# A change to a kernel

A Trainium2 kernel in raw Bass. Each change is traced through the code before it is run; then its result is given, and at the end why.

## The inputs

From the reference program:

~~~python
D_MODEL = 1024
BATCH = 1
SEQ = 512
DEPTH = 2
GRID_W = 64
CTX_LEN = 256
HEAD_DIM = 64
N_HEADS_TOTAL = D_MODEL // HEAD_DIM
A_HEADS = N_HEADS_TOTAL // 2
A_KV_HEADS = A_HEADS // 4
A_REP = A_HEADS // A_KV_HEADS
B_HEADS = N_HEADS_TOTAL // 4
C_HEADS = N_HEADS_TOTAL // 4
DIFF_DIM = HEAD_DIM // 2
WIN_H_MAX = 8
WIN_W = 16
Q_BLOCK = 128
FFN_DIM = ((8 * D_MODEL // 3 + 127) // 128) * 128
ROPE_THETA = 10000.0
EPS = 1e-6
IN_SIZES = (A_HEADS * HEAD_DIM, A_KV_HEADS * HEAD_DIM, A_KV_HEADS * HEAD_DIM,
            B_HEADS * HEAD_DIM, B_HEADS * HEAD_DIM, B_HEADS * HEAD_DIM,
            C_HEADS * HEAD_DIM, C_HEADS * HEAD_DIM, C_HEADS * HEAD_DIM)
IN_COLS = A_HEADS * HEAD_DIM + 2 * A_KV_HEADS * HEAD_DIM + 3 * B_HEADS * HEAD_DIM + 3 * C_HEADS * HEAD_DIM
CHUNK = 64
QBLOCK = 128
MIX_WIDTH = D_MODEL
CONV_WIDTH = MIX_WIDTH // 4
CONV_K = 3
ATT_WIDTH = (MIX_WIDTH - CONV_WIDTH) // 2
DSA_HEADS = ATT_WIDTH // HEAD_DIM
ROPE_DIM = HEAD_DIM // 4
def setup_inputs(seed=0):
    out = dict(first_inputs(seed))
    for name, value in second_inputs(seed + 1).items():
        if name != "x":
            out[name + "_2"] = value
    return out
def setup_inputs(seed=0):
    import zlib
    import numpy as np
    out = dict(_drawn_inputs(seed))
    spreads = {}
    factors = {'b_ada': 3.048,
     'g_norm1': 8.0,
     'gq_a': 8.0,
     'gk_a': 8.0,
     'gq_b': 8.0,
     'gk_b': 8.0,
     'rpb_b': 8.0,
     'gq_c': 8.0,
     'gk_c': 8.0,
     'lambda_q1': 8.0,
     'lambda_k1': 8.0,
     'lambda_q2': 8.0,
     'lambda_k2': 6.825,
     'g_subln': 21.672,
     'g_norm2': 8.0,
     'conv_b': 8.0,
     'rel_bias_2': 3.241}
    for name, (base, spread) in spreads.items():
        noise = np.random.default_rng([zlib.crc32(name.encode()), seed]).standard_normal(out[name].shape)
        drawn = base * np.exp(spread * noise) if base else spread * noise
        out[name] = __import__('jax').numpy.asarray(drawn.astype(out[name].dtype))
    for name, factor in factors.items():
        out[name] = (out[name] * factor).astype(out[name].dtype)
    return out
~~~

## The kernel

This version passes the check below. Parts that the changes do not touch are left out, as marked.

~~~python
import math
from contextlib import ExitStack
import numpy as np
import concourse.bass as bass
from concourse import mybir
F32 = mybir.dt.float32
F32R = mybir.dt.float32r
I32 = mybir.dt.int32
ALU = mybir.AluOpType
ACT = mybir.ActivationFunctionType
AX = mybir.AxisListType
P = 128
D = 1024
KT = D // P
SEQ = 512
CTX = 256
MEM = 256
DEPTH = 2
GRID_W = 64
HEAD = 64
# ... lines 21 to 23 left out
FT = FFN // P
# ... lines 25 to 116 left out
            add(("mix_in", l), "w_in_2", l, 0, KT, tile["pieces"])
# ... lines 118 to 125 left out
        for step in ffn_steps(GROUPS_2, 1):
# ... lines 127 to 148 left out
GROUPS_2 = [(0, 8), (8, 8), (16, 8), (24, 8)]
# ... lines 150 to 181 left out
    before = [m for m in range(j) if m % 2 == j % 2 and ("blk" in tiles[m] or is_value(tiles[m]))]
# ... lines 183 to 194 left out
CHUNKS, IDS = weight_chunks()
# ... lines 196 to 208 left out
def build(nc, A, out, counts):
# ... lines 210 to 215 left out
    def mark(name, key, by=1):
        totals[name] = totals.get(name, 0) + by
        assert (name, key) not in marked, (name, key)
        marked.add((name, key))
        counts[name, key] = totals[name]
        return sems[name], by
    def at(name, key):
        if strict:
            return sems[name], counts[name, key]
        return sems[name], counts.get((name, key), 1)
    marked = set()
    strict = bool(counts)
    with ctx:
        def sb(name, shape, dt=F32, where=ctx):
            return where.enter_context(nc.sbuf_tensor(name, shape, dt))
        sb("align", [P, 96])
        XT = sb("x_t", [P, KT, SEQ])
        CT = sb("ctx_t", [P, KT, CTX])
        HH = sb("h_hi", [P, KT, SEQ], F32R)
# ... lines 235 to 241 left out
        PACK = sb("const_sb", [P, 8 * P + 64 + 2 + 6 + 1])
# ... lines 243 to 250 left out
        EPSC = sb("eps_cols", [P, 4])
# ... lines 252 to 259 left out
        TOK = sb("tok_stats", [P, 11, 4])
        WARM = sb("table_warm", [P, 16])
        PS = ctx.enter_context(nc.psum_tensor("psum", [P, 8, 512], F32))
        IDENT, FLIP, BLK64, BLK32, PAIR, HALF_D, HALF_I, CAUSAL = (PACK[:, i * P:(i + 1) * P] for i in range(8))
# ... lines 264 to 314 left out
        DMASK = sb("sel_mask", [P, 4, SEQ], where=ph)
# ... lines 316 to 319 left out
        ROPE2 = sb("rope_2", [P, 4, SEQ], where=ph)
        BNS = sb("slice_stats", [P, 4, KT, 6], where=ph)
        TOKMV = sb("mean_var", [P, 4, 2], where=ph)
# ... lines 323 to 334 left out
        OUTS = sb("out_nat", [P, 4, D], where=ph)
# ... lines 336 to 342 left out
        for name in ("w_hi", "w_lo", "w_used", "consts_in", "lam_in", "rows_in", "first_rows_in", "gains_in", "x_in", "ctx_in", "mem_in",
                     "bias_in", "rel_in", "rope_in", "tab_in", "bias2_in", "pad_written", "rel_written", "rel_flipped", "zeroed", "x_ready", "first_turned", "first_used", "ada_rows", "ada_turned", "ada_taken", "v_turned", "mem_hi_made", "mem_lo_made", "turned", "turned_taken", "param_step", "param_act",
                     "ada_done", "sq_ready", "sum_step", "stat_done", "tok_step", "tok_var", "tok_std", "tok_rstd", "tok_mean", "rstd_spread", "mean_spread",
                     "ln_turned", "ln_stat", "norm_step", "norm_mid", "h_hi", "h_lo", "h_lo_pool",
                     "lin_done", "raw_copied", "raw_squared", "v_copied", "blk_done", "blk_std", "qk_step",
                     "rot_done", "rope_step", "scores_done", "bias_step", "neg_max", "exp_done", "mix_step", "sum_recip", "recip_turned", "recip_copied",
# ... lines 349 to 356 stand in the diff
                     "conv_b": A["conv_b"].rearrange("l (r p) -> (l r) p", p=P),
                     "conv_w_2": A["conv_w_2"].rearrange("l t (r p) -> (l t r) p", p=P),
                     "c": A["c"].rearrange("b (r p) -> (b r) p", p=P),
                     "c_ctx": A["c_ctx"].rearrange("(r p) -> r p", p=P)}
        FIRST_ROWS = ("c", "c_ctx", "b_ada", "g_norm1", "g_norm2")
        def row_pieces(name):
            c0, n = PCOL[name]
            view = ROW_VIEWS[name] if name in ROW_VIEWS else A[name].rearrange("l (r p) -> (l r) p", p=P)
# ... lines 365 to 373 left out
        def _(sp):
            def rest_of_rows():
                for name in PCOL:
                    if name not in FIRST_ROWS + ("gains",):
                        for a, to, view in row_pieces(name):
                            sp.dma_start(to, view).then_inc(*mark("rows_in", (name, a), 16))
                for i, name in enumerate(("lambda_q1", "lambda_k1", "lambda_q2", "lambda_k2")):
                    for l in range(DEPTH):
                        sp.dma_start(LAMV[:, l, i, :], A[name][l:l + 1, :].broadcast_to([P, 32])).then_inc(
# ... lines 383 to 385 left out
            for i in range(4):
                if i == 3:
                    sp.wait_ge(*at("turned", "first_rows"))
                    rest_of_rows()
                w = A["w_ada"][0, :, i * 4 * P:(i + 1) * 4 * P].rearrange("(k p) n -> p k n", p=P)
                sp.dma_start(WA[:, i, :, :], w).then_inc(*mark(f"ada_in{i}", "first", 16))
            def table(l, n):
                if n == 0:
                    if l == 0:
                        sp.wait_ge(*at("first_used", ADA_FIRST - 1))
                    else:
                        sp.wait_ge(*at("h_hi", (("n1", "c", l), 0)))
                if n < 4:
                    sp.dma_start(ROPE[:, n, :], A["const_rope"][:, n, :]).then_inc(*mark("rope_in", (l, n), 16))
                    return
                if (l, n) == (0, 4):
                    sp.wait_ge(*at("pad_written", "rpb"))
# ... lines 403 to 410 left out
            for c, (name, layer, k0, nk, pieces) in enumerate(CHUNKS):
                if c - 1 in tables:
                    table(*tables[c - 1])
                if c == rel[6]:
                    sp.wait_ge(*at("zeroed", "rows"))
                    sp.dma_start(RELR[:, 127:127 + REL_SIZE], A["rel_reversed"].rearrange("l h r -> (l h) r")).then_inc(
                        *mark("rel_in", "last", 16))
                if c == rel[20]:
                    sp.wait_ge(*at("zeroed", "rel"))
                    sp.dma_start(REL_PAD[:, :], RELR[:, :]).then_inc(*mark("rel_written", "last", 16))
                if c >= NRAW:
                    sp.wait_ge(*at("w_used" if CHUNKS[c - NRAW][0] == "w_ada" else "w_lo", c - NRAW))
                if name == "w_out":
                    src = pieces[0][2]
                    w = A[name][layer, :, src:src + P]
                    for half in range(2):
                        sp.dma_start(RAW[64 * half:64 * half + 64, c % NRAW, 0:4, :],
                                     w[256 * half:256 * half + 256, :].rearrange("(k p) n -> p k n", p=64)).then_inc(
                                         *mark(f"w_loaded{c % NRAW}", (c, half), 16))
                    sp.dma_start(RAW[:, c % NRAW, 4:KT, :], w[512:D, :].rearrange("(k p) n -> p k n", p=P)).then_inc(
                        *mark(f"w_loaded{c % NRAW}", c, 16))
                    continue
                if name == "w_ada":
                    src = pieces[0][2]
                    w = A[name][layer, k0 * P:(k0 + nk) * P, src:src + 4 * P].rearrange("(k p) n -> p k n", p=P)
                    sp.dma_start(wide(RAW[:, c % NRAW]), w).then_inc(*mark(f"w_loaded{c % NRAW}", c, 16))
                    continue
                for n, (dst, width, src) in enumerate(pieces):
                    w = A[name][layer, k0 * P:(k0 + nk) * P, src:src + width].rearrange("(k p) n -> p k n", p=P)
# ... lines 440 to 450 stand in the diff
        def tok(S):
            return TOK[:, RMS.index(S), 0:TOKENS[S[1]] // P]
        LN_MEAN, LN_VAR, LN_STD, LN_SHIFT = (TOK[:, len(RMS) + i, :] for i in range(4))
# ... lines 454 to 461 left out
        def ln_bank(S):
            return 0 if S[0] == "ln3" else 4
        def ln_stat_bank(S, k):
            return ln_bank(S) + 1 + 2 * (k % 2)
        def lo_on_pool(S, k):
            return S[0] in ("ln2", "ln3") and k % 4 != 3
# ... lines 468 to 654 left out
        def _(pool):
# ... lines 656 to 663 left out
            def short_conv(l):
                for m in range(2):
                    cb, cc, ch = (QK2[:, 13 + 2 * i + m, :] for i in range(3))
                    tap_of = QK2[:, 4, :]
                    for i in range(3):
                        pool.wait_ge(*at("raw_copied", (("mix_in", l), 8 + 2 * i + m)))
                    own("cv_step", (l, m, "u"), nc.gpsimd.tensor_tensor(cc, cc, ch, ALU.mult))
                    own("cv_step", (l, m, 2), nc.gpsimd.tensor_scalar(ch, cc, prm("conv_w_2", l * 6 + 4 + m), None, ALU.mult))
                    pool.wait_ge(*at("idx_relu", (l, len(INDEX_STEPS) - 1)))
                    for back, tap in ((1, 1), (2, 0)):
                        own("cv_step", (l, m, tap, "scaled"), nc.gpsimd.tensor_scalar(
                            tap_of, cc, prm("conv_w_2", l * 6 + 2 * tap + m), None, ALU.mult))
                        own("cv_step", (l, m, tap), nc.gpsimd.tensor_tensor(ch[:, back:SEQ], ch[:, back:SEQ],
                                                                          tap_of[:, 0:SEQ - back], ALU.add))
                    own("cv_step", (l, m, "y"), nc.gpsimd.tensor_tensor(ch, ch, cb, ALU.mult))
            for c, (name, _, _, nk, _) in enumerate(CHUNKS):
                if c in norms:
                    S = norms[c]
                    for k in range(KT):
                        if lo_on_pool(S, k):
                            pool.wait_ge(*at("x_ready", (S, k)))
                            nc.gpsimd.tensor_tensor(HL[:, k, :], XT[:, k, :], HH[:, k, :].bitcast(F32),
                                                    ALU.subtract).then_inc(*mark("h_lo_pool", (S, k)))
                for l in range(DEPTH):
# ... lines 688 to 691 left out
                pool.wait_ge(*at("w_hi", c))
                step = 2 if name in ("w_in", "w_in_2") else 4 if c in IDS["ffn", "c", 0] and nk == KT else nk
                for k in range(0, nk, step):
# ... lines 695 to 700 stand in the diff
                for k in range(nk):
                    if k == 4 and amid is not None:
                        amid()
                    if ready is not None:
                        pe.wait_ge(*ready(k))
                    if normed is not None:
                        pe.wait_ge(*at("h_lo_pool" if lo_on_pool(normed, k) else "h_lo", (normed, k)))
                    for n, (a, b) in enumerate(((0, 0), (0, 1), (1, 0))):
# ... lines 709 to 720 left out
            def first_tiles(cs, T, normed):
                ws = [weights(c) for c in cs[:2]]
                for k in range(KT):
                    pe.wait_ge(*at("h_hi", (normed, k)))
# ... lines 725 to 728 left out
                    pe.wait_ge(*at("h_lo_pool" if lo_on_pool(normed, k) else "h_lo", (normed, k)))
# ... lines 730 to 744 left out
            def keep_busy(n, bank):
                for _ in range(n):
                    pe.matmul(PS[:, bank, :], IDENT, PACK[:, 0:4 * P], start=True, stop=True)
# ... lines 748 to 770 left out
            def spread(S):
                pe.wait_ge(*at("tok_rstd", S))
                tok_rows(7, tok(S)).then_inc(*mark("rstd_spread", S))
                if S != ("n1", "c", 0):
                    keep_busy(2, 6 if S[0] == "n1" else 3)
            def ln_turn(ln, S, first, k):
# ... lines 777 to 782 stand in the diff
            def aux_bank_free(S, tiles, j):
                p = aux_before(tiles, j)
                if p is not None:
                    pe.wait_ge(*at("v_copied" if is_value(tiles[p]) else "blk_std", (S, p)))
            def turn_values(S, j, T):
                for t in range(T // P):
                    m = pe.transpose(PS[:, 4 + j % 2, t * P:(t + 1) * P], SQ[j % 2][:, t * P:(t + 1) * P], IDENT)
                m.then_inc(*mark("v_turned", (S, j)))
            def ada_product(bank, w, nk, done, j, last):
                for k in range(nk):
                    g = 32 * (k + done) % P
                    m = pe.matmul(PS[g:g + 2, bank, :], SILU[:, j + k, :], w(k), start=j + k < 4, stop=j + k >= last - 4)
# ... lines 795 to 848 left out
            def out_ready(att):
# ... lines 850 to 1025 left out
            def layer_norm(S, R, first, mem_tiles=None):
                b = ln_bank(S)
                if mem_tiles is not None:
                    mem_tiles([0], lambda: ln_turn(S, R, first, KT - 1))
                    mem_tiles([1])
                else:
                    keep_busy(1, b)
                    ln_turn(S, R, first, KT - 1)
                    keep_busy(3, b)
                pe.wait_ge(*at("tok_rstd", S))
                tok_rows(b + 2, LN_STD).then_inc(*mark("rstd_spread", S))
                pe.wait_ge(*at("tok_mean", S))
# ... lines 1038 to 1044 stand in the diff
                ada_turn(FIRST_ROW, lambda n: PS[:, 4, 8 * b + 2 * n:8 * b + 2 * n + 2]).then_inc(*mark("first_turned", b))
            pe.wait_ge(*at("consts_in", "pack"))
            pe.wait_ge(*at("first_rows_in", "last"))
            pe.wait_ge(*at("zeroed", "prows"))
            pe.transpose(PS[:, 3, 0:P], PROWS[:, 0, :], IDENT)
            pe.transpose(PS[:, 3, P:2 * P], PROWS[:, PCOL["c"][0] // P, :], IDENT).then_inc(*mark("turned", "first_rows"))
# ... lines 1051 to 1053 left out
            def first_block(b):
                pe.wait_ge(*at(f"ada_in{b}", "first"))
# ... lines 1056 to 1070 left out
            def late_params():
                pe.wait_ge(*at("rows_in", "rel_const"))
                pe.wait_ge(*at("gains_in", "last"))
# ... lines 1074 to 1076 left out
            for l in range(DEPTH):
# ... lines 1078 to 1099 left out
                def turn_mem():
                    pe.wait_ge(*at("mem_in", "last"))
# ... lines 1102 to 1108 left out
            for l in range(DEPTH):
                def logits(step, half):
# ... lines 1111 to 1118 left out
                    for n in index_logits(step, half):
                        t, h = INDEX_STEPS[n]
                        if n == 0:
                            pe.wait_ge(*at("rope_step", (("mix_in", l), 2, "sum")))
                            pe.wait_ge(*at("v_copied", (("mix_in", l), 3)))
# ... lines 1124 to 1132 left out
                project(("mix_in", l), mixer_tiles(), IDS["mix_in", l], SEQ, {0: HALF_D, 2: HALF_I},
                        ("ln3", l - 1) if l else None, logits, None if l else lambda k: at("h_lo", ("x", k)))
                att = attention_plan_2(l)
                S, n = ("mix_in", l), len(mixer_tiles())
# ... lines 1137 to 1158 left out
                    tile_t(IDS["mem_q", l][n], PS[:, lin_bank(n), 0:SEQ], H, SEQ, normed=None if n else ("ln1", l))
                att = attention_plan_3(l)
                attend(att, before=[at("raw_copied", (("mem_q", l), KT - 1))], before_turn=[at("v_copied", (kv, 2 * KT - 1))])
# ... lines 1162 to 1175 stand in the diff
                nk = CHUNKS[c][3]
                act.wait_ge(*at(f"w_loaded{c % NRAW}", c))
                if c >= NSPLIT:
                    act.wait_ge(*at("w_used", c - NSPLIT))
                nc.scalar.activation(WH[:, c % NSPLIT, 0:nk, :], RAW[:, c % NRAW, 0:nk, :], ACT.Copy).then_inc(
                    *mark("w_hi", c))
            def gain_rows():
                for l in range(DEPTH):
                    for i, name in enumerate(GAINS):
                        c = PCOL["gains"][0] + l * len(GAINS) + i
                        w = A[name].shape[1]
                        to = PROWS[c % P:c % P + 1, c // P, :].rearrange("p (r w) -> p r w", w=w)
                        act.dma_start(to, A[name][l:l + 1, :].unsqueeze(1).broadcast_to([1, P // w, w])).then_inc(
                            *mark("gains_in", "last" if (l, i) == (DEPTH - 1, len(GAINS) - 1) else (name, l), 16))
# ... lines 1190 to 1206 left out
            def rms_std(S):
                act.wait_ge(*at("stat_done", S))
                nc.scalar.activation(tok(S), rms_sums(S), ACT.Sqrt, bias=EPSC[:, 0:1]).then_inc(
                    *mark("tok_std", S))
            def norm(S, T, bias, first):
                split_beside_norm(first)
                for k in range(KT):
                    act.wait_ge(*at("norm_mid", (S, k)))
                    nc.scalar.activation(HH[:, k, 0:T], TMP[k % 2][:, 0:T], ACT.Identity, bias=bias(k)).then_inc(
                        *mark("h_hi", (S, k)))
            def project(S, tiles, cs, T, dst, off, beside=lambda i, half: None):
                n = len(tiles)
                for i in range(n + 1):
                    beside(i - 1, 0)
                    if i < n:
# ... lines 1222 to 1234 left out
                        nc.scalar.activation(to, ps, ACT.Copy, scale=t.get("scale", 1.0)).then_inc(
                            *mark("raw_copied", (S, i)))
                    j = i - 1
                    if 0 <= j < n and "blk" in tiles[j]:
# ... lines 1239 to 1241 left out
                        nc.scalar.activation(TMP[j % 2][:, 0:T], PS[:, 4 + j % 2, 0:T], ACT.Sqrt,
                                             bias=EPSC[:, 0:1], scale=1.0 / (64, 32)[tiles[j]["blk"]]).then_inc(
# ... lines 1244 to 1273 left out
            def attend(att, beside=None):
# ... lines 1275 to 1287 left out
                for i in range(len(steps) + 5):
                    if S[0] == "att2" and CONV_AT <= i < CONV_AT + 2:
                        m = i - CONV_AT
                        act.wait_ge(*at("cv_step", (S[1], m, "y")))
                        nc.scalar.activation(HH[:, m, :], QK2[:, 17 + m, :], ACT.Copy).then_inc(*mark("cv_hi", (S[1], m)))
                    for block in ada_last(S, i - 1):
# ... lines 1294 to 1296 left out
                        nc.scalar.activation(AROW[:, :], PS[:, 7, :], ACT.Copy).then_inc(*mark("ada_rows", block))
# ... lines 1298 to 1317 left out
                    for o in spread_at(att, i):
                        act.wait_ge(*at("sub_taken", (S, groups[o]["bank"])))
                        nc.scalar.activation(sub_stats(att, o), sub_stats(att, o), ACT.Sqrt, bias=EPSC[:, 0:1],
                                             scale=1.0 / HEAD).then_inc(*mark("sub_std", (S, o)))
# ... lines 1322 to 1324 left out
                    if o is not None:
# ... lines 1326 to 1332 left out
                        nc.scalar.activation(recip_rows(att, n), PS[:, turn_bank(b), 0:n], ACT.Copy).then_inc(
                            *mark("recip_copied", (S, b)))
                    o = att["ends"].get(i - 2)
                    if o is not None:
# ... lines 1337 to 1339 left out
                        else:
                            nc.scalar.activation(att_out(att, o, HH), att_scaled(att), ACT.Copy).then_inc(
                                *mark("o_hi", (S, o)))
                    for o in spread_at(att, i - 1):
                        act.wait_ge(*at("sub_normed", (S, groups[o]["spread_bank"])))
                        nc.scalar.activation(att_out(att, o, HH), diff_out(att, o), ACT.Copy).then_inc(
# ... lines 1346 to 1348 left out
                if beside is not None:
                    for i in range(len(steps) + 5, len(steps) + 7):
                        beside(i)
# ... lines 1352 to 1357 stand in the diff
                downs = {}
                steps = ffn_steps(groups, parts)
                for n, step in enumerate(steps):
# ... lines 1361 to 1366 left out
                def hidden_hi(q):
# ... lines 1368 to 1371 left out
                    nc.scalar.activation(GH[:, g % 2, j, 0:T], mid(MG, q, T), ACT.Copy).then_inc(
                        *mark("hid_hi", (S, q)))
                up = 0
                for n, step in enumerate(steps):
                    split_ahead(cs[n])
                    if step[0] == "down":
                        if S == ("ffn", "x", DEPTH - 1) and step[1] == 1 and 2 <= step[2] < 6:
# ... lines 1379 to 1384 stand in the diff
                    if q >= mids(T):
                        act.wait_ge(*at("hid_lo", (S, q - mids(T))))
                    if parts == 2:
                        i = part * FT + q
                        nc.scalar.activation(mid((MU, MG)[part], q, T), PS[:, lin_bank(up), 0:T], ACT.Identity,
                                             bias=prm("conv_b", l * 2 * FT + i),
                                             scale=prm("conv_w", l * 6 * FT + 2 * FT + i)).then_inc(
# ... lines 1392 to 1409 left out
            def layer_norm(S, cs=None, evict=None, first=None):
                if first is not None:
                    split_beside_norm(first)
                if cs is not None:
                    split_ahead(cs[0])
                    split_ahead(cs[1])
                act.wait_ge(*at("tok_var", S))
                nc.scalar.activation(LN_STD, TOKMV[:, :, 1], ACT.Sqrt, bias=EPSC[:, 1:2]).then_inc(*mark("tok_std", S))
                if cs is not None:
                    evict(0)
                name = S[0]
                for k in range(KT):
                    if cs is not None:
                        split_ahead(cs[k + 2])
# ... lines 1424 to 1432 stand in the diff
            act.wait_ge(*at("zeroed", "prows"))
            pieces = [piece for name in FIRST_ROWS for piece in row_pieces(name)]
            for n, (a, to, view) in enumerate(pieces):
                act.dma_start(to, view).then_inc(*mark("first_rows_in", "last" if n == len(pieces) - 1 else a, 16))
            for i in range(6):
                src = A["x"][0, i * P:(i + 1) * P, :] if i < 4 else A["ctx"][0, (i - 4) * P:(i - 3) * P, :]
                act.dma_start(XN[:, i, :], src).then_inc(*mark("x_in" if i < 4 else "ctx_in", i, 16))
            act.wait_ge(*at("zeroed", "rpb"))
            act.dma_start(RPBR[:, 48:79], A["rpb_b"].rearrange("l h a b -> (l h a) b")).then_inc(*mark("bias_in", "rpb", 16))
# ... lines 1442 to 1447 left out
            def first_row(b):
# ... lines 1449 to 1451 left out
                nc.scalar.activation(FIRST_ROW, PS[:, 4 + b, :], ACT.Copy).then_inc(*mark("ada_rows", (0, b)))
# ... lines 1453 to 1469 left out
            for l in range(DEPTH):
                for s in ("c", "x"):
# ... lines 1472 to 1474 left out
                    if (s, l) == ("c", 0):
                        act.wait_ge(*at("bias_in", "rpb"))
                        act.dma_start(RPB_PAD, RPBR[:, :].unsqueeze(1).broadcast_to([120, 64, P])).then_inc(
# ... lines 1478 to 1489 left out
                for s in streams(l):
                    norm(("n2", s, l), TOKENS[s], lambda k: MOD[:, l, 24 + k, int(s == "c"):int(s == "c") + 1],
                         IDS["ffn", s, l][0])
                    if l == DEPTH - 1:
                        act.wait_ge(*at("h_lo", (("n2", s, l), KT - 1)))
                        for i in range(2):
                            act.dma_start(MEMN[:, i, :], A["mem_2"][0, i * P:(i + 1) * P, :]).then_inc(
                                *mark("mem_in", "last" if i else 0, 16))
                        act.dma_start(POSI, A["positions_2"][0:1, :].broadcast_to([P, SEQ])).then_inc(
# ... lines 1499 to 1501 left out
            for l in range(DEPTH):
                if l == 0:
                    act.wait_ge(*at("rel_written", "last"))
# ... lines 1505 to 1514 left out
                project(("mix_in", l), mixer_tiles(), IDS["mix_in", l], SEQ, QK2, 0, beside)
                attend(attention_plan_2(l))
                kv = ("mem_kv", l)
                act.wait_ge(*at("cv_lo", (l, 1)))
                nc.scalar.activation(MH[:, :, :], CT[:, :, :], ACT.Copy).then_inc(*mark("mem_hi_made", l))
                out_proj(("mix_out", l), IDS["mix_out", l], SEQ, XT, ln=("ln1", l))
                def evict(n):
# ... lines 1522 to 1524 left out
                    nc.scalar.activation(MK[:, n, :] if n < KT else SQ[n % 2][:, 0:MEM], PS[:, lin_bank(n), 0:MEM],
                                         ACT.Copy).then_inc(*mark("raw_copied", (kv, n)))
                layer_norm(("ln1", l), IDS[kv], evict)
# ... lines 1528 to 1531 left out
                for n in range(KT):
                    split_ahead(IDS["mem_q", l][n])
                    act.wait_ge(*at("w_used", IDS["mem_q", l][n]))
                    nc.scalar.activation(MQ[:, n, :], PS[:, lin_bank(n), :], ACT.Copy, scale=1.0 / 16).then_inc(
                        *mark("raw_copied", (("mem_q", l), n)))
# ... lines 1537 to 1553 stand in the diff
                ins.then_inc(*mark(name, key))
                dve.wait_ge(*at(name, key))
            def lo(name, key, out_ap, full, hi):
# ... lines 1557 to 1564 left out
            def rms_rstd(S):
                dve.wait_ge(*at("tok_std", S))
# ... lines 1567 to 1575 left out
            def norm(S, src, T, gain, bias):
                dve.wait_ge(*at("rstd_spread", S))
                for k in range(KT + 1):
                    if k < KT:
                        if k >= 2:
                            dve.wait_ge(*at("h_lo", (S, k - 2)))
                        nc.vector.scalar_tensor_tensor(TMP[k % 2][:, 0:T], src[:, k, 0:T], gain(k), PS[:, 7, 0:T],
                                                       ALU.mult, ALU.mult).then_inc(*mark("norm_mid", (S, k)))
                    if k:
                        j = k - 1
                        dve.wait_ge(*at("h_hi", (S, j)))
                        nc.vector.scalar_tensor_tensor(HL[:, j, 0:T], TMP[j % 2][:, 0:T], bias(j),
                                                       HH[:, j, 0:T].bitcast(F32), ALU.add, ALU.subtract).then_inc(
                                                           *mark("h_lo", (S, j)))
            def project(S, tiles, cs, T, dst, off, tables, v_dst, beside=lambda i, half: None):
                n = len(tiles)
                rotated = []
                for i in range(n + 2):
                    beside(i - 1, 0)
                    j = i - 1
                    if 0 <= j < n and "blk" in tiles[j]:
# ... lines 1597 to 1602 left out
                        nc.vector.scalar_tensor_tensor(q, q, HG[:, S[2], t["gain"]:t["gain"] + 1], r, ALU.mult,
                                                       ALU.mult).then_inc(*mark("qk_step", (S, j, "norm")))
                    j = i - 2
                    if 0 <= j < n and tiles[j]["kind"] == "qk" and tiles[j]["rope"] is not None:
# ... lines 1607 to 1611 left out
                        if prev:
                            dve.wait_ge(*at("rope_step", (S, prev[-1], "sum")))
# ... lines 1614 to 1618 left out
                        own("rope_step", (S, j, "cos"), nc.vector.tensor_tensor(q, q, tables[:, t["rope"], 0:T], ALU.mult))
                        nc.vector.tensor_tensor(q, q, r, ALU.add).then_inc(*mark("rope_step", (S, j, "sum")))
# ... lines 1621 to 1797 left out
            def ffn(S, cs, T, l, groups, parts, x, gate, rms=None, ln=None, first=None, before_last=None):
                total = sum(n for _, n in groups)
                place = [(g, j) for g, (_, n) in enumerate(groups) for j in range(n)]
                def product(q):
                    if parts == 2:
                        dve.wait_ge(*at("silu_ready", (S, q)))
                        nc.vector.tensor_tensor(mid(MG, q, T), mid(MG, q, T), mid(MU, q, T),
                                                ALU.mult).then_inc(*mark("prod_ready", (S, q)))
                    else:
# ... lines 1807 to 1809 left out
                        nc.vector.tensor_tensor(mid(MG, q, T), mid(MU, q, T), mid(MU, q, T),
                                                ALU.mult).then_inc(*mark("prod_ready", (S, q)))
# ... lines 1812 to 1816 left out
                for n, step in enumerate(ffn_steps(groups, parts)):
# ... lines 1818 to 1833 left out
                    if S == ("ffn", "x", 0) and up == 14:
                        dve.wait_ge(*at("rel_in", "last"))
# ... lines 1836 to 1838 left out
                    if parts == 2:
# ... lines 1840 to 1845 left out
                        nc.vector.scalar_tensor_tensor(
                            m[:, 0:T - 1], ps[:, 1:T], prm("conv_w", i + 4 * FT), m[:, 0:T - 1],
                            ALU.mult, ALU.add).then_inc(*mark("conv_step", (S, up, "after")))
# ... lines 1849 to 1857 left out
                    else:
                        product(q)
                        if q >= 1:
                            hidden_lo(q - 1)
# ... lines 1862 to 1869 stand in the diff
                    m = nc.vector.bn_aggr(TOKMV[:, t, :], BNS[:, t, :, :].rearrange("p k c -> p (k c)"))
                    m.then_inc(*mark("tok_var", S if t == 3 else (S, t)))
# ... lines 1872 to 1880 stand in the diff
                for k in range(KT):
                    own("norm_step", (S, k), nc.vector.tensor_tensor(XT[:, k, :], XT[:, k, :], PS[:, b + 2, :], ALU.mult))
                    if k == 0:
                        dve.wait_ge(*at("mean_spread", S))
                    nc.vector.tensor_tensor(XT[:, k, :], XT[:, k, :], PS[:, b + 3, :], ALU.subtract).then_inc(
                        *mark("norm_mid", (S, k)))
                    if k >= 2:
                        low(k - 2)
                low(KT - 2)
                low(KT - 1)
# ... lines 1891 to 1893 left out
            nc.vector.memset(EPSC[:, 0:1], EPS).then_inc(*mark("zeroed", "eps"))
            nc.vector.memset(EPSC[:, 1:2], LN_EPS).then_inc(*mark("zeroed", "ln_eps"))
# ... lines 1896 to 1911 left out
            def lam_sums():
                prod = WORK[:, 2048 + 2 * P:2048 + 3 * P].rearrange("p (l a d) -> p l a d", l=2, a=2)
                dve.wait_ge(*at("lam_in", "last"))
# ... lines 1915 to 1920 left out
            def lam_ends():
                dve.wait_ge(*at("param_act", "lam_exp"))
                for l in range(DEPTH):
# ... lines 1924 to 1928 left out
                    nc.vector.tensor_scalar(HG[:, l, 6:7], prm("gains", l * len(GAINS) + 6), 1.0 - lam_init, None,
                                            ALU.mult).then_inc(*mark("param_step", ("g_sub", l)))
# ... lines 1931 to 1934 left out
            def gain_mod(l, a, b):
                for w, name in enumerate(("g_norm1", "g_norm2")):
                    if not a <= 8 + 24 * w < b:
                        continue
                    for s in range(2):
                        nc.vector.scalar_tensor_tensor(GMOD[:, l, w, s, :], MOD[:, l, 8 + 24 * w:16 + 24 * w, s], 1.0,
                                                       prm_range(name, l * KT, KT), ALU.add, ALU.mult).then_inc(
# ... lines 1942 to 1954 left out
            for l in range(DEPTH):
# ... lines 1956 to 1984 left out
                for s in streams(l):
# ... lines 1986 to 1989 left out
                    ffn(("ffn", s, l), IDS["ffn", s, l], TOKENS[s], l, GROUPS_1, 2, x,
                        lambda k: MOD[:, l, 40 + k, si:si + 1], rms=("n1", s, l + 1) if l + 1 < DEPTH else None,
                        first="x" if l == DEPTH - 1 else None, before_last=turn_mem if l == DEPTH - 1 else None)
            for l in range(DEPTH):
                def beside(step, half):
                    if 2 <= step < 5 and half == 0:
# ... lines 1996 to 2000 left out
                        nc.vector.tensor_tensor(TBK[:, 2 * pair:2 * pair + 2, P:2 * P], ps[:, :, P:2 * P],
                                                CAUSAL.unsqueeze(1).broadcast_to([P, 2, P]), ALU.add).then_inc(
                                                    *mark("bias_step", ("rel", l, pair)))
                    if step == INDEX_FIRST and half == 0:
                        dve.wait_ge(*at("v_copied", (("mix_in", l), 3)))
                        own("idx_step", (l, "weights"), nc.vector.tensor_scalar(IW[:, :, :], DV[:, :, 64:72], 8.0 ** -0.5,
                                                                               None, ALU.mult))
                    for n in index_logits(step, half):
# ... lines 2009 to 2018 left out
                        if h == 7:
                            last = DMASK[:, t, t * P:nk]
# ... lines 2021 to 2030 left out
                    if step == 2 and half == 0:
                        nc.vector.tensor_copy(DMASK[:, 0, 0:P], CAUSAL).then_inc(*mark("bias_step", ("first", l)))
                project(("mix_in", l), mixer_tiles(), IDS["mix_in", l], SEQ, QK2, 0, ROPE2,
# ... lines 2034 to 2037 left out
                out_proj(("mix_out", l), IDS["mix_out", l], SEQ, XT, lambda k: None, ln=("ln1", l))
                layer_norm(("ln1", l))
# ... lines 2040 to 2042 left out
                                          PS[:, 4 + n % 2, 0:MEM].rearrange("p (t c) -> p t c", c=P)).then_inc(
                                              *mark("v_copied", (("mem_kv", l), n)))
                attend(attention_plan_3(l))
# ... lines 2046 to 2052 stand in the diff
        'ln1_b_2', 'w_mq_2', 'w_mkv_2', 'w_mo_2', 'ln2_g_2', 'ln2_b_2', 'w_ff1_2', 'w_ff2_2', 'ln3_g_2', 'ln3_b_2']
def kernel(**inputs):
    import numpy as _np
# ... lines 2056 to 2073 left out
~~~

## The check

Each version is built for the chip and then run in the instruction-level simulator with its race detector on. The run must end, and the outputs must be finite and agree with the reference within bounds. A version can fail by a data race, a semaphore race, a deadlock, NaN or inf, wrong values, a read of memory that it has not written, or a refusal by the build. The simulator fills memory that was never written with NaN and refuses most reads of bytes that still belong to an earlier tile.

## Change 1, to the kernel above

~~~diff
--- before.py
+++ after.py
@@ -349,8 +349,17 @@
                      "group_turned", "pt_copied_act", "pt_copied_dve", "pv_done", "o_step", "o_squared", "sub_sum", "sub_taken", "sub_rstd", "sub_spread",
                      "sub_std", "sub_normed", "o_hi", "o_lo", "resid", "mid_ready", "conv_step", "silu_ready", "prod_ready", "hid_hi",
                      "hid_lo", "down_done", "trig_step", "trig_act", "idx_done", "idx_relu", "idx_step",
-                     "cv_step", "cv_hi", "cv_lo", "out_turned", "out_copied", "out_stored"):
+                     "cv_step", "cv_hi", "cv_lo", "rows_out_in", "slice_copied", "out_normed", "out_gained", "out_ready", "out_ready_pool", "out_stored"):
             sem(name)
+        ROWS_OUT = [ROPE2[:, 2 * i:2 * i + 2, :].rearrange("p a c -> p (a c)") for i in range(2)]
+        LAST = ("ln3", DEPTH - 1)
+        ADD_ON_POOL = (0, 2, 4, 6)
+        def out_piece(u):
+            t, c = u // 2, SEQ * (u % 2)
+            return OUTS[:, t, c:c + SEQ]
+        def row_piece(i, u):
+            c = SEQ * (u % 2)
+            return ROWS_OUT[i][:, c:c + SEQ]
         block = ctx.enter_context(nc.Block())
         ROW_VIEWS = {"b_ada": A["b_ada"].rearrange("l (r p) -> (l r) p", p=P),
                      "conv_w": A["conv_w"].rearrange("l t (r p) -> (l t r) p", p=P),
@@ -440,11 +449,15 @@
                     key = c if n == len(pieces) - 1 else (c, n)
                     sp.dma_start(RAW[:, c % NRAW, 0:nk, dst:dst + width], w).then_inc(
                         *mark(f"w_loaded{c % NRAW}", key, 16))
+            for u in range(8):
+                sp.wait_ge(*at("out_ready_pool" if u in ADD_ON_POOL else "out_ready", u))
+                t, c = u // 2, SEQ * (u % 2)
+                sp.dma_start(out[0, t * P:(t + 1) * P, c:c + SEQ], out_piece(u)).then_inc(*mark("out_stored", u, 16))
+            sp.wait_ge(*at("out_stored", 7))
         def mids(T):
             return 3 * SEQ // T
         def mid(M, q, T):
             return M[:, :, :].rearrange("p r c -> p (r c)").rearrange("p (q t) -> p q t", t=T)[:, q % mids(T), :]
-        OUT_BANK = (0, 7, 4, 1, 5, 2, 6, 3)
         def lin_bank(i):
             return i % 4
         RMS = [(kind, s, l) for l in range(DEPTH) for kind in ("n1", "n2") for s in streams(l if kind == "n2" else 0)]
@@ -695,6 +708,9 @@
                     m = nc.gpsimd.tensor_tensor(WL[:, c % NSPLIT, k:k + step, :], RAW[:, c % NRAW, k:k + step, :],
                                                 WH[:, c % NSPLIT, k:k + step, :].bitcast(F32), ALU.subtract)
                 m.then_inc(*mark("w_lo", c))
+            for u in ADD_ON_POOL:
+                pool.wait_ge(*at("out_gained", u))
+                nc.gpsimd.tensor_tensor(out_piece(u), out_piece(u), row_piece(1, u), ALU.add).then_inc(*mark("out_ready_pool", u))
         @block.tensor
         def _(pe):
             def product(out_ap, lhs, rhs, nk, normed=None, amid=None, ready=None):
@@ -777,6 +793,8 @@
                 pe.wait_ge(*at("resid", (S, first + k)))
                 if k >= 2:
                     pe.wait_ge(*at("ln_stat", (ln, k - 2, 3)))
+                    if ln == LAST:
+                        pe.wait_ge(*at("slice_copied", k - 2))
                 for t in range(4):
                     m = pe.transpose(PS[:, ln_stat_bank(ln, k), t * P:(t + 1) * P], XT[:, k, t * P:(t + 1) * P], IDENT)
                 m.then_inc(*mark("ln_turned", (ln, k)))
@@ -1038,7 +1056,7 @@
                 tok_rows(b + 3, LN_SHIFT).then_inc(*mark("mean_spread", S))
                 if mem_tiles is not None:
                     mem_tiles([2, 3])
-                elif S != ("ln3", DEPTH - 1):
+                else:
                     keep_busy(2, b)
             def first_turn(b):
                 pe.wait_ge(*at("ada_rows", (0, b)))
@@ -1162,14 +1180,10 @@
                 out_proj(("mem_out", l), IDS["mem_out", l], SEQ, att, ("ln2", l))
                 layer_norm(("ln2", l), ("mem_out", l), 0)
                 ffn(("ff", l), IDS["ff", l], SEQ, GROUPS_2, 1, ("ln2", l), ("ln3", l))
-                layer_norm(("ln3", l), ("ff", l), KT * (len(GROUPS_2) - 1))
-            for i in (0, 2, 4, 6, 1, 3, 5, 7):
-                for k in range(4):
-                    if i < 2:
-                        pe.wait_ge(*at("x_ready", (("ln3", DEPTH - 1), 4 * i + k)))
-                    m = pe.transpose(PS[:, OUT_BANK[i], k * P:(k + 1) * P], XT[:, 4 * (i % 2) + k, i // 2 * P:(i // 2 + 1) * P],
-                                     IDENT)
-                m.then_inc(*mark("out_turned", i))
+                if ("ln3", l) != LAST:
+                    layer_norm(("ln3", l), ("ff", l), KT * (len(GROUPS_2) - 1))
+            keep_busy(1, ln_bank(LAST))
+            ln_turn(LAST, ("ff", DEPTH - 1), KT * (len(GROUPS_2) - 1), KT - 1)
         @block.scalar
         def _(act):
             def split(c):
@@ -1352,6 +1366,10 @@
             def sine(i):
                 act.wait_ge(*at("trig_step", (i, "max")))
                 nc.scalar.activation(ROPE2[:, i, :], ROPE2[:, i, :], ACT.Sin).then_inc(*mark("trig_act", i))
+            def slice_out(n):
+                act.wait_ge(*at("ln_stat", (LAST, n, 3)))
+                nc.scalar.activation(OUTS[:, :, n * P:(n + 1) * P], PS[:, ln_stat_bank(LAST, n), :].rearrange("p (t c) -> p t c", c=P),
+                                     ACT.Copy).then_inc(*mark("slice_copied", n))
             def ffn(S, cs, T, l, groups, parts, x, rms=None, ln=None, first=None):
                 total = sum(n for _, n in groups)
                 place = [(g, j) for g, (_, n) in enumerate(groups) for j in range(n)]
@@ -1379,6 +1397,8 @@
                             sine(step[2] - 2)
                         if step[1] == len(groups) - 1:
                             beside_residual(S, step[1] * KT, step[2], T, x, rms, ln, first)
+                            if ln == LAST and step[2]:
+                                slice_out(step[2] - 1)
                         continue
                     q, part = up // parts, up % parts
                     act.wait_ge(*at("w_used", cs[n]))
@@ -1424,9 +1444,8 @@
                         evict(k + 1)
                     act.wait_ge(*at("norm_mid", (S, k)))
                     b, g = prm(name + "_b_2", S[1] * KT + k), prm(name + "_g_2", S[1] * KT + k)
-                    if S != ("ln3", DEPTH - 1):
-                        nc.scalar.activation(HH[:, k, :], XT[:, k, :], ACT.Identity, bias=b, scale=g).then_inc(
-                            *mark("h_hi", (S, k)))
+                    nc.scalar.activation(HH[:, k, :], XT[:, k, :], ACT.Identity, bias=b, scale=g).then_inc(
+                        *mark("h_hi", (S, k)))
                     nc.scalar.activation(XT[:, k, :], XT[:, k, :], ACT.Identity, bias=b, scale=g).then_inc(
                         *mark("x_ready", (S, k)))
             act.dma_start(PACK[:, :], A["const_pack"]).then_inc(*mark("consts_in", "pack", 16))
@@ -1537,17 +1556,23 @@
                 attend(attention_plan_3(l))
                 out_proj(("mem_out", l), IDS["mem_out", l], SEQ, XT, ln=("ln2", l))
                 layer_norm(("ln2", l), first=IDS["ff", l][0])
+                if l == DEPTH - 1:
+                    act.wait_ge(*at("rope_step", (("mix_in", l), 7, "sum")))
+                    for i, name in enumerate(("ln3_g_2", "ln3_b_2")):
+                        act.dma_start(ROWS_OUT[i], A[name][l:l + 1, :].broadcast_to([P, D])).then_inc(
+                            *mark("rows_out_in", "last" if i else 0, 16))
                 ffn(("ff", l), IDS["ff", l], SEQ, l, GROUPS_2, 1, XT, ln=("ln3", l))
-                layer_norm(("ln3", l), first=IDS["mix_in", l + 1][0] if l + 1 < DEPTH else None)
-            for i in (0, 2, 4, 6, 1, 3, 5, 7):
-                act.wait_ge(*at("out_turned", i))
-                nc.scalar.activation(OUTS[:, i // 2, 512 * (i % 2):512 * (i % 2) + 512], PS[:, OUT_BANK[i], :], ACT.Copy).then_inc(
-                    *mark("out_copied", i))
-                if i % 2:
-                    act.wait_ge(*at("out_copied", i))
-                    act.dma_start(out[0, i // 2 * P:(i // 2 + 1) * P, :], OUTS[:, i // 2, :]).then_inc(
-                        *mark("out_stored", i, 16))
-            act.wait_ge(*at("out_stored", 7))
+                if ("ln3", l) != LAST:
+                    layer_norm(("ln3", l), first=IDS["mix_in", l + 1][0])
+            slice_out(KT - 1)
+            act.wait_ge(*at("tok_var", LAST))
+            nc.scalar.activation(LN_STD, TOKMV[:, :, 1], ACT.Sqrt, bias=EPSC[:, 1:2]).then_inc(*mark("tok_std", LAST))
+            act.wait_ge(*at("slice_copied", KT - 1))
+            act.wait_ge(*at("tok_mean", LAST))
+            for u in range(8):
+                t = u // 2
+                nc.scalar.activation(out_piece(u), out_piece(u), ACT.Identity, bias=LN_SHIFT[:, t:t + 1],
+                                     scale=LN_STD[:, t:t + 1]).then_inc(*mark("out_normed", u))
         @block.vector
         def _(dve):
             def own(name, key, ins):
@@ -1862,8 +1887,7 @@
                         if q == total - 1:
                             hidden_lo(q)
                     up += 1
-            def layer_norm(S):
-                b = ln_bank(S)
+            def token_stats(S):
                 ln_slice(S, KT - 1)
                 dve.wait_ge(*at("ln_stat", (S, KT - 1, 3)))
                 for t in range(4):
@@ -1872,9 +1896,12 @@
                 dve.wait_ge(*at("tok_var", S))
                 dve.wait_ge(*at("tok_std", S))
                 own("tok_rstd", S, nc.vector.reciprocal(LN_STD, LN_STD))
+            def layer_norm(S):
+                b = ln_bank(S)
+                token_stats(S)
                 nc.vector.tensor_tensor(LN_SHIFT, TOKMV[:, :, 0], LN_STD, ALU.mult).then_inc(*mark("tok_mean", S))
                 def low(k):
-                    if S != ("ln3", DEPTH - 1) and not lo_on_pool(S, k):
+                    if not lo_on_pool(S, k):
                         dve.wait_ge(*at("x_ready", (S, k)))
                         lo("h_lo", (S, k), HL[:, k, :], XT[:, k, :], HH[:, k, :])
                 dve.wait_ge(*at("rstd_spread", S))
@@ -2046,7 +2073,19 @@
                 out_proj(("mem_out", l), IDS["mem_out", l], SEQ, XT, lambda k: None, ln=("ln2", l))
                 layer_norm(("ln2", l))
                 ffn(("ff", l), IDS["ff", l], SEQ, l, GROUPS_2, 1, XT, lambda k: None, ln=("ln3", l))
-                layer_norm(("ln3", l))
+                if ("ln3", l) != LAST:
+                    layer_norm(("ln3", l))
+            token_stats(LAST)
+            nc.vector.scalar_tensor_tensor(LN_SHIFT, TOKMV[:, :, 0], -1.0, LN_STD, ALU.mult, ALU.mult).then_inc(
+                *mark("tok_mean", LAST))
+            dve.wait_ge(*at("rows_out_in", "last"))
+            for u in range(8):
+                dve.wait_ge(*at("out_normed", u))
+                nc.vector.tensor_tensor(out_piece(u), out_piece(u), row_piece(0, u), ALU.mult).then_inc(*mark("out_gained", u))
+                if u not in ADD_ON_POOL:
+                    dve.wait_ge(*at("out_gained", u))
+                    nc.vector.tensor_tensor(out_piece(u), out_piece(u), row_piece(1, u), ALU.add).then_inc(
+                        *mark("out_ready", u))
 _INS = ['x', 'c', 'ctx', 'c_ctx', 'w_ada', 'b_ada', 'g_norm1', 'w_in', 'gq_a', 'gk_a', 'gq_b', 'gk_b', 'rpb_b', 'gq_c',
         'gk_c', 'lambda_q1', 'lambda_k1', 'lambda_q2', 'lambda_k2', 'g_subln', 'w_out', 'g_norm2', 'w_up', 'conv_w',
         'conv_b', 'w_down', 'mem_2', 'positions_2', 'w_in_2', 'conv_w_2', 'rel_bias_2', 'w_mix_out_2', 'ln1_g_2',
~~~

### Trace

1. Hunks in order.
- Semaphores: `out_turned` and `out_copied` go; `rows_out_in`, `slice_copied`, `out_normed`, `out_gained`, `out_ready` and `out_ready_pool` come. `ROWS_OUT` views ROPE2 as two [128,1024] rows; `LAST`, `ADD_ON_POOL`, `out_piece` and `row_piece` are added.
- SP: eight stores at the tail; `OUT_BANK` removed.
- Pool: four tail adds.
- PE `ln_turn`: extra wait on `slice_copied`. The `layer_norm` exception is dropped. The last layer_norm and the output transposes are replaced by `keep_busy` and one `ln_turn`.
- ACT: `slice_out` in the last down steps and at the tail; gain and bias rows loaded by DMA; new tail.
- DVE: `token_stats` split out; new tail.

2. Data layout. `ln_turn` puts XT[:, k, t*128:...] transposed at columns t*128 of bank `ln_stat_bank(ln, k)`, with `ln_bank` 0 for ln3: bank 1 for even k, bank 3 for odd k. `slice_out(n)` reads that bank as p t c and writes OUTS[:, :, n*128:(n+1)*128]. For n=0 this is columns 0..127, for n=3 it is 384..511, for n=7 it is 896..1023. Partition p of block t is token t*128+p, which matches `out[0, t * P:(t + 1) * P, c:c + SEQ]` with c 0 or 512. Both sides have 128x4x128 elements, and an fp32 PSUM read by ScalarE is legal.

3. Can ACT's bank read collide with DVE or PE? The PSUM page of the Trainium skill makes even two reads of one bank and quadrant by different engines a collision. DVE reads slice n for its statistics, and ACT first waits `ln_stat (LAST, n, 3)`, the last of the slice's four groups. DVE's slice n+1 lies in the other bank. DVE slice n+2 needs turn n+2, and that turn waits `slice_copied k - 2`. For k=2, PE needs copy 0; for k=7, copy 5. Turns 0 and 1 have no new reader before them. `keep_busy(1, ln_bank(LAST))` writes bank 0, which no copy reads. The down banks are in left-out lines; ln3's bank set starts at 0 in unchanged code, and the old tail read all eight banks only after the ffn.

4. Does the extra wait close a cycle? ACT in down step j calls `split_ahead(cs[n])` first, then `slice_out(j-1)`. That needs DVE statistics of slice j-1, which need PE's turn j-1, which needs `resid` 24+j-1.
- j=1: copy 0 needs resid 24 and turn 0. The explicit tail turn is 7, so turns 0..6 belong to the loop, one per down step after the first. Turn 0 in step 1 may follow the down product 1, whose weights ACT has already split.
- j=4: copy 3 needs turn 3, and turn 3 needs copy 1, issued at step 2.
- j=7: copy 6 needs turn 6, which needs copy 4, issued at step 5.
- Tail: turn 7 needs copy 5; ACT `slice_out(7)` follows copy 6, while PE is already at turn 7.
The exact place of the turn in PE's ffn is left out; the statement above uses only the tail call. No ring appears.

5. Statistics and the tail. DVE `token_stats(LAST)` runs slice 7, waits for it, aggregates, marks `tok_var`, then waits `tok_std`. ACT waits `tok_var`, writes LN_STD and marks `tok_std`. DVE inverts LN_STD through `own`, which waits for itself, then forms LN_SHIFT = (mean * -1) * rstd and marks `tok_mean`. ACT waits `tok_mean`, which covers both the reciprocal and the shift. The activation page gives func(scale*in+bias), so the result is x*rstd - mean*rstd, the right sign. Both operands are [128,1] fp32 SBUF columns.

6. Is OUTS complete before the in-place normalisation? Piece 0 spans slices 0..3 and piece 1 spans 4..7. ACT waits `slice_copied KT-1`, count 8, an engine-attached count from one in-order queue, so all copies have landed. Every column was written by copies 0..7.

7. Handoffs. u=0: ACT marks `out_normed` 1; DVE waits for it, multiplies, marks `out_gained` 1; Pool waits 1, adds, marks `out_ready_pool` 1; SP stores. u=1: DVE waits `out_gained` 2 on its own multiply, adds, marks `out_ready` 1; SP waits that. u=7: `out_gained` 8 and `out_ready` 4. Pool's waits are 1, 3, 5, 7. Keys are distinct and each semaphore has one producing engine. SP's last wait is 8*16=128, the full total, so no partial DMA count can satisfy it. Pool operands are all SBUF fp32, and same-partition elementwise work stays on one core.

8. Are the rows safe in ROPE2? The DMA on the ACT queue waits `rope_step (("mix_in", 1), 7, "sum")`. The add marking it follows the read `tables[:, t["rope"], 0:T]` behind `own`. If a later tile than 7 had rope, would a read be open? Tiles 8..13 are `cb`, `cc`, `ch` of `short_conv`, taken directly from `raw_copied`, so none of these six rotates; any tile after 13 stands in left-out `mixer_tiles`. Whether tile 7 itself carries rope stands in left-out `mixer_tiles`; a missing key would be an error in the strict build. Even so, ACT reaches this point after attention, two output projections and ln2 of that layer, each behind DVE results. The sines in ROPE2 are from the last ffn of the first model, before those rope reads. The load ends at `rows_out_in last` = 32, both DMAs. DVE waits for it before piece 0, and Pool's read follows through `out_gained`. ROWS_OUT[1] covers tables 2 and 3, disjoint from ROWS_OUT[0]; sizes 2*512=1024 equal D.

9. Is the early write of OUTS new trouble? It now starts in down step 1 of the last ff, where before it came after everything. OUTS is its own `sb("out_nat", ..., where=ph)` tensor, printed after ROPE2, BNS and TOKMV, which are all live in this stretch. The lines between are left out, so another scope cannot be excluded; what is printed shows no view of OUTS by another user.

10. Removed marks. `x_ready`, `h_hi`, `norm_mid`, `rstd_spread` and `mean_spread` for LAST are no longer made. Their waiters were PE's output transposes, now removed, and the `layer_norm` bodies of ACT and DVE, both skipped for LAST. `norms[c]` on Pool is tied to following chunks, and nothing follows LAST. `tok_std`, `tok_var`, `tok_rstd` and `tok_mean` for LAST are each marked once. The semaphore total rises by four; the printed names come to little over a hundred, against the 256 on the core, of which some are reserved.

11. Weighing. No fault was met. The riskiest new access is ACT's read of banks 1 and 3 beside DVE and PE, closed by `act.wait_ge(*at("ln_stat", (LAST, n, 3)))` and the `slice_copied` wait in `ln_turn`. What remains is the unseen scope of OUTS and the rope of tile 7 and of any tile after 13. The forecast is a pass.

Verdict before the run: it passes the check (chance of passing: 84 in 100).

### Result

The version passed the check. It also gave the right result on a Trainium2 chip.

## Why change 1 passed

A near version failed with a data race:

~~~text
PsumBankConflict: PSUM bank conflict (core 0): Activation READ(psum) and the earlier DVE READ(psum) both use PSUM bank 1, partitions 0-31, and nothing orders them: the earlier instruction is DVE instruction #2847 and engine Activation is only synchronized with DVE instructions through #2843.
Prior Instruction I-35683 : DVE BNStats out=[dt.float32@slice_stats_set+144:[[192, 128], [1, 6]]] in=[dt.float32@psum_set+896:[[4096, 128], [1, 128]]]  update:S[ln_stat]++1
[cut]
~~~

From that version to this one:

~~~diff
--- before.py
+++ after.py
@@ -1368,5 +1368,5 @@
                 nc.scalar.activation(ROPE2[:, i, :], ROPE2[:, i, :], ACT.Sin).then_inc(*mark("trig_act", i))
             def slice_out(n):
-                act.wait_ge(*at("ln_turned", (LAST, n)))
+                act.wait_ge(*at("ln_stat", (LAST, n, 3)))
                 nc.scalar.activation(OUTS[:, :, n * P:(n + 1) * P], PS[:, ln_stat_bank(LAST, n), :].rearrange("p (t c) -> p t c", c=P),
                                      ACT.Copy).then_inc(*mark("slice_copied", n))
~~~

The likeliest break is `slice_out`. ScalarE now copies the PSUM bank whose columns VectorE reads with BNStats for the token statistics. The PSUM page's rule decides the case: two engines must not access one bank and quadrant at once, reads against reads included, and the message applies it.

The line that holds is `act.wait_ge(*at("ln_stat", (LAST, n, 3)))`: the copy starts only after the fourth statistics read of the slice. Against the next writer, `ln_turn` waits `slice_copied` of `k - 2`, so turn 2 cannot refill bank 1 before copy 0 is done.

The near version waited `ln_turned` instead, which proves that PE's transposes finished, but not that VectorE's statistics reads of the slice did. Its message names that pair: an Activation read against a DVE BNStats in bank 1. The input offset 896 is 512 + 384, block t = 3 of bank 1. The output offset 144 is 3 * 48, so t = 3, k = 0. That is exactly the instruction whose increment `(LAST, 0, 3)` the passing version awaits. Activation was synchronized with DVE only through #2843, while the read was #2847.

The later handoffs `out_normed`, `out_gained`, `out_ready` and `out_ready_pool` each follow the instruction that made the piece.

The trace in hindsight. Step 3 decided it: it named the read-against-read hazard and both closing waits, and the near version's message confirms that pair. One clause of step 10 is false: it lists `h_hi` for LAST among the marks no longer made, but the old code already skipped it with `if S != ("ln3", DEPTH - 1):`. This changes nothing in the outcome. Recounted: four more semaphores, Pool waits 1, 3, 5, 7, the store total 8 * 16 = 128, and rows total 32. Step 4 rests on the left-out place of the turns in PE's ffn, step 8 on left-out `mixer_tiles`, step 9 on the left-out scope of OUTS, and step 3 on the left-out down banks. The pass settles these for the simulator: no deadlock, missing key or overlap was reported. The chip run gave the right result, which shows no harm there but does not prove the order on every timing. The near version on a chip: not run.

To carry over. When a second engine is given a read of a PSUM bank that another engine also reads, check that its wait covers the other reader's last access, not just the write by TensorE, and that the next write into that bank waits for both readers.
